# Hybrid layer: feed-forward, gated delta and retention mixing, feed-forward, final norm

A Trainium2 kernel in Tile, and a series of changes to it. Each change is traced through the code, then its result is given.

The kernel keeps 256 tokens of width 2048 in `x` and runs a feed-forward block, a mixer and a second feed-forward block over it, with a norm before each and one at the end. Every large product splits both operands into a high and a low float32r part and sums three matmuls per term in PSUM, while `Stream.take` fetches weight pieces ahead in the order of a fixed plan. In the mixer, generators in the lanes `chains`, `convs` and `side` are stepped by `advance` between units of the big products, and only the front generator of a lane runs. PE, DVE and Activation follow the order in which the code issues their work, so that order fixes what Tile sees as written before read. `evacuated` moves product results to SBUF through the two-slot `pe` ring or a tile of its own, and `until` steps the lanes until a stated condition holds.

## The inputs

The reference program's inputs, by name, type and shape:

~~~text
x: float32 [1, 256, 2048]
positions: int32 [1, 256]
norm_ffn1_w: float32 [1, 2048]
ffn1_w_gate: float32 [1, 2048, 5632]
ffn1_w_up: float32 [1, 2048, 5632]
ffn1_w_down: float32 [1, 5632, 2048]
norm_mix_w: float32 [1, 2048]
w_in: float32 [1, 2048, 8208]
conv_w: float32 [1, 4, 3072]
gdn_a_log: float32 [1, 8]
gdn_dt_bias: float32 [1, 8]
gdn_norm_w: float32 [1, 128]
w_out: float32 [1, 2048, 2048]
norm_ffn2_w: float32 [1, 2048]
ffn2_w_gate: float32 [1, 2048, 5632]
ffn2_w_up: float32 [1, 2048, 5632]
ffn2_w_down: float32 [1, 5632, 2048]
norm_final_w: float32 [2048]
~~~

## The kernel

This version passes the check below. Parts that the changes do not touch are left out, as marked.

~~~python
import math
from collections import deque
from contextlib import ExitStack
from functools import partial
from itertools import islice
import numpy as np
import concourse.bass as bass
import concourse.tile as tile
from concourse import mybir
from concourse._compat import with_exitstack
F32 = mybir.dt.float32
F32R = mybir.dt.float32r
AF = mybir.ActivationFunctionType
ALU = mybir.AluOpType
PSUM = bass.MemoryType.PSUM
P = 128
T = 256
NT = T // P
D = 2048
KD = D // P
FF = 5632
NB = 512
HD = 128
NH = 8
EPS = 1e-6
Q = 32
KEPT = 4
LEAD = 3
PAD = 8
NLEV = 7
HALF = P // 2
LEV0 = 5
B0 = 1 << LEV0
RET_W = NH * HD
O_RQ, O_RK, O_RV, O_RG = 0, RET_W, 2 * RET_W, 3 * RET_W
O_GQ, O_GK, O_GV, O_GZ = (4 * RET_W + i * RET_W for i in range(4))
O_AB = 8 * RET_W
N_IN = 8 * RET_W + 2 * NH
OUT_ORDER = [(4 * i + j, r0 + j) for i, r0 in enumerate((NH, NH + 4, 0, 4)) for j in range(4)]
C_ID = 0
C_U = C_ID + P
C_SL = C_U + P
C_LEV = C_SL + P
C_INVF = C_LEV + (NLEV - LEV0) * HALF
C_DEC = C_INVF + 64
C_END = C_DEC + NH * T
def _constants():
    c = np.zeros((P, C_END), np.float32)
    i = np.arange(P)
    r, s = i[:, None], i[None, :]
    c[:, C_ID:C_ID + P] = r == s
    c[:, C_U:C_U + P] = r <= s
    c[:, C_SL:C_SL + P] = r > s
    def level(k):
        b = 1 << k
        return (r // (2 * b) == s // (2 * b)) & (r % (2 * b) >= b) & (s % (2 * b) < b)
# ... lines 57 to 69 left out
def hybrid_layer(ctx: ExitStack, tc: tile.TileContext, a: dict, out: bass.AP):
    nc = tc.nc
    V, S, G, PE = nc.vector, nc.scalar, nc.gpsimd, nc.tensor
    E = mybir.EngineType
    const = ctx.enter_context(tc.tile_pool(name="const", bufs=1))
    keep = ctx.enter_context(tc.tile_pool(name="keep", bufs=1))
    small = ctx.enter_context(tc.tile_pool(name="small", bufs=2))
    wraw = ctx.enter_context(tc.tile_pool(name="wraw", bufs=4))
    wsp = ctx.enter_context(tc.tile_pool(name="wsp", bufs=4))
    acc = ctx.enter_context(tc.tile_pool(name="acc", bufs=4, space=PSUM))
    mx = ctx.enter_context(tc.tile_pool(name="mx", bufs=2, space=PSUM))
    cv = ctx.enter_context(tc.tile_pool(name="cv", bufs=1, space=PSUM))
    qd = ctx.enter_context(tc.tile_pool(name="qd", bufs=1, space=PSUM))
    x = keep.tile([P, NT, D], F32, name="x")
    xv = a["x"][0].rearrange("(t p) d -> p t d", p=P)
    ident = const.tile([P, P], F32, name="ident")
    nwt = const.tile([P, 3, KD], F32, name="nwt")
    xtv = a["xt"][:, 3 * KD:].rearrange("p (k t) -> p k t", t=T)
    cexp = {}
    for e in (-0.5, 0.5):
        t = const.tile([P, 1], F32, name=f"cexp{'n' if e < 0 else 'p'}")
        V.memset(t, e)
        cexp[e] = t
    S.copy(const.tile([P, 1], F32, name="act"), t)
    zero = small.tile([P, NB], F32, name="junk", bufs=1)
    V.memset(zero, 0.0)
    warm = mx.tile([P, NB], F32, name="mx")
    for n in (NB, NB - P):
        PE.matmul(warm[:, :n], lhsT=zero[:, :P], rhs=zero[:, :n], start=True, stop=True)
    xh = keep.tile([P, KD, T], F32R, name="xh")
    xl = keep.tile([P, KD, T], F32R, name="xl")
    def weight_piece(src, k, n, pool=wsp, both=None):
        raw = wraw.tile([P, k, n], F32, name="raw")
        nc.sync.dma_start(raw, src)
        if both is None:
            both = pool.tile([P, k, n], F32R, name="whi"), pool.tile([P, k, n], F32R, name="wlo")
        hi, lo = both
        S.copy(hi, raw)
        V.tensor_tensor(lo, raw, hi.bitcast(F32), ALU.subtract)
        return hi, lo
    def split(hi, lo, src):
        S.copy(hi, src)
        V.tensor_tensor(lo, src, hi.bitcast(F32), ALU.subtract)
    def triple(o, left, k, t, hi, lo, first, last):
        lh, ll = left(k)
        sh = lh[:, t * P:(t + 1) * P]
        sl = ll[:, t * P:(t + 1) * P]
        PE.matmul(o, lhsT=sh, rhs=hi, start=first, stop=False)
        PE.matmul(o, lhsT=sh, rhs=lo, start=False, stop=False)
        PE.matmul(o, lhsT=sl, rhs=hi, start=False, stop=last)
    def product_pieces(rows, w, c0, sizes=()):
        k, sizes = 0, list(sizes)
        while k < len(rows):
            n = sizes.pop(0) if sizes else 2
            r0 = rows[k][1]
            yield range(k, k + n), w[r0 * P:(r0 + n) * P, c0:c0 + NB].rearrange("(k p) f -> p k f", p=P)
            k += n
    class Stream:
        def __init__(self):
            self.plan, self.ready, self.at, self.lead = [], deque(), 0, 0
        def add(self, w, pieces, pool=None):
            self.plan += [(w, src, len(ks), pool) for ks, src in pieces]
        def take(self, w, n):
            while self.at < len(self.plan) and len(self.ready) <= self.lead:
                name, src, k, pool = self.plan[self.at]
                self.ready.append((name, k, weight_piece(src, k, NB, pools[pool] if pool else wsp)))
                self.at += 1
            name, k, parts = self.ready.popleft()
            assert (name, k) == (w, n)
            return parts
    stream, pools = Stream(), {}
    def whole(w, rows, c0, sizes=()):
        stream.add((w.tensor.name, c0), product_pieces(rows, w, c0, sizes))
    def product_units(left, w, rows, c0, sizes=()):
        accs = [acc.tile([P, NB], F32, name="acc") for _ in range(NT)]
        def units():
            for ks, _ in product_pieces(rows, w, c0, sizes):
                hi, lo = stream.take((w.tensor.name, c0), len(ks))
                for j, k in enumerate(ks):
                    for t in range(NT):
                        triple(accs[t], left, rows[k][0], t, hi[:, j, :], lo[:, j, :], k == 0, k == len(rows) - 1)
                        yield
        return accs, units()
    def staggered_product(left, w, rows, c0, kept):
        accs = [acc.tile([P, NB], F32, name="acc") for _ in range(NT)]
        pieces = list(product_pieces(rows, w, c0))
        split_pieces = {}
        def piece(i, t):
            if t == 0:
                split_pieces[i] = stream.take((w.tensor.name, c0), len(pieces[i][0]))
            hi, lo = split_pieces[i]
            for j, k in enumerate(pieces[i][0]):
                triple(accs[t], left, rows[k][0], t, hi[:, j, :], lo[:, j, :], k == 0, k == len(rows) - 1)
# ... lines 163 to 175 left out
    def do_later():
        while later:
            later.popleft()()
    def beside(units, every=2):
        for i, _ in enumerate(units):
            if (i + 1) % every == 0 and i > 1 and later:
                later.popleft()()
    def product(*args, every=2):
        accs, units = product_units(*args)
        beside(units, every)
        return accs
    def x_left(k):
        return xh[:, k, :], xl[:, k, :]
    def vector_transposed(dst, src):
        dv = dst.rearrange("p n (t c) -> p t n c", t=NT)
        sv = src.rearrange("p t (n c) -> p t n c", c=P)
        def piece(r):
            for q in range(0, P, Q):
                V.transpose(dv[q:q + Q, :, :, r:r + Q], sv[r:r + Q, :, :, q:q + Q])
        return [partial(piece, r) for r in range(0, P, Q)]
    def square_sum(ssq, b, t):
        junk = small.tile([P, NB], F32, name="junk", bufs=1)
        S.activation(junk, x[:, t, b * NB:(b + 1) * NB], AF.Square, accum_out=ssq[:, t, b:b + 1])
    def norm_tile(i, k, xt, early=False):
        w = nwt[:, i, k:k + 1]
        hi, lo = xh[:, k, :], xl[:, k, :]
        if early:
            V.tensor_scalar_mul(hi, xt, w)
        else:
            S.mul(hi, xt, w)
        V.scalar_tensor_tensor(lo, xt, w, hi.bitcast(F32), ALU.mult, ALU.subtract)
    def norm_pair(i, k):
        pt = mx.tile([P, 2, T], F32, name="mx")
        for j in range(2):
            for t in range(NT):
                PE.transpose(pt[:, j, t * P:(t + 1) * P], x[:, t, (k + j) * P:(k + j + 1) * P], ident)
        for j in range(2):
            norm_tile(i, k + j, pt[:, j, :])
    def norm_block(ssq, i, b, xt=None):
        kb = NB // P
        ks = range(b * kb, (b + 1) * kb)
        def squares():
            for t in range(NT):
                square_sum(ssq, b, t)
        if xt is None:
            return [partial(norm_pair, i, k) for k in ks[::2]] + [squares]
        return (vector_transposed(xt, x[:, :, b * NB:(b + 1) * NB]) + [partial(norm_tile, i, k, xt[:, k - ks[0], :]) for k in ks]
                + [squares])
    def power(dst, src, e, w):
        G.tensor_tensor(dst, src, cexp[e][:, 0:1].broadcast_to([P, w]), ALU.pow)
    def row_factor(ssq):
        w = ssq.shape[1]
        r = small.tile([P, w], F32, name="rms")
        V.tensor_reduce(r, ssq, mybir.AxisListType.X, ALU.add)
        V.tensor_scalar(r, r, 1.0 / D, EPS, ALU.mult, ALU.add)
        q = small.tile([P, w], F32, name="rfac")
        power(q, r, -0.5, w)
        return q
    def ffn(idx, factor, after, lead=None):
        wg, wu, wd = a[f"ffn{idx}_w_gate"][0], a[f"ffn{idx}_w_up"][0], a[f"ffn{idx}_w_down"][0]
        nblk, nout = FF // NB, D // NB
        halves = [range(0, (nblk + 1) // 2), range((nblk + 1) // 2, nblk)]
        kb = NB // P
        rf = None
        with (tc.manual_schedule(engines={E.PE, E.DVE, E.Activation}), tc.tile_pool(name=f"ffn{idx}", bufs=1) as hp, tc.tile_pool(name=f"ffe{idx}", bufs=1) as ep,
              tc.tile_pool(name=f"wlast{idx}", bufs=KEPT) as wl):
            pools["last"] = wl
            if idx == 1:
                hp.tile([P, PAD], F32, name="pad")
            hh = hp.tile([P, len(halves[0]) * kb, T], F32R, name="hh")
            hl = hp.tile([P, len(halves[0]) * kb, T], F32R, name="hl")
            def h_left(k):
                return hh[:, k, :], hl[:, k, :]
            for hf in halves:
                rows = [(k, k) for k in range(KD)]
                for i, b in enumerate(hf):
                    u = None
                    if b == 0 and lead:
                        g, gs = product_units(x_left, wg, rows, 0, (1, 1))
                        u, us = product_units(x_left, wu, rows, 0)
                        for k in range(0, KD, 2):
                            lead(k, ep)
                            for units in (gs, us):
                                deque(islice(units, 2 * NT), 0)
                            stream.lead = 1
                        stream.lead = LEAD
                    else:
                        g = product(x_left, wg, rows, b * NB)
                    if rf is None:
                        rf = factor()
                    sg = ep.tile([P, NT, NB], F32, name="sg", bufs=4 - idx)
                    for t in range(NT):
                        S.activation(sg[:, t, :], g[t], AF.Silu, scale=rf[:, t:t + 1])
                    u = u or product(x_left, wu, rows, b * NB)
                    h = ep.tile([P, NT, NB], F32, name="h", bufs=4 - idx)
                    for t in range(NT):
                        V.scalar_tensor_tensor(h[:, t, :], u[t], rf[:, t:t + 1], sg[:, t, :], ALU.mult, ALU.mult)
                    ht = ep.tile([P, kb, T], F32, name="ht")
                    later.extend(vector_transposed(ht, h))
                    for j in range(0, kb, 2):
                        ks = slice(i * kb + j, i * kb + j + 2)
                        later.append(partial(split, hh[:, ks, :], hl[:, ks, :], ht[:, j:j + 2, :]))
                r0 = hf[0] * kb
                rows = [(k, r0 + k) for k in range(len(hf) * kb)]
                last = hf is halves[1]
                for b in range(nout):
                    if last and idx == 2 and b == nout - 1:
                        o = staggered_product(h_left, wd, rows, b * NB, KEPT)
                    else:
                        o = product(h_left, wd, rows, b * NB)
                    for t, ot in enumerate(o):
                        xs = x[:, t, b * NB:(b + 1) * NB]
                        V.scalar_tensor_tensor(xs, ot, 0.5, xs, ALU.mult, ALU.add)
                        if last:
                            after(b, t, ep)
    def rows_of(k0, n):
        return [(k, k0 + k) for k in range(n)]
    def ffn_plan(idx, lead):
        wg, wu, wd = a[f"ffn{idx}_w_gate"][0], a[f"ffn{idx}_w_up"][0], a[f"ffn{idx}_w_down"][0]
        nblk, nout, kb = FF // NB, D // NB, NB // P
        halves = [range(0, (nblk + 1) // 2), range((nblk + 1) // 2, nblk)]
        for hf in halves:
            for b in hf:
                if b == 0 and lead:
                    g = list(product_pieces(rows_of(0, KD), wg, 0, (1, 1)))
                    u = list(product_pieces(rows_of(0, KD), wu, 0))
                    gn, un = (wg.tensor.name, 0), (wu.tensor.name, 0)
                    stream.add(gn, g[:1])
                    g = g[1:]
                    for i in range(len(u)):
                        stream.add(gn, g[i:i + 1])
                        stream.add(un, u[i:i + 1])
                else:
                    whole(wg, rows_of(0, KD), b * NB)
                    whole(wu, rows_of(0, KD), b * NB)
            rows = rows_of(hf[0] * kb, len(hf) * kb)
            for b in range(nout):
                if idx == 2 and hf is halves[1] and b == nout - 1:
                    pieces = list(product_pieces(rows, wd, b * NB))
                    stream.add((wd.tensor.name, b * NB), pieces[:-KEPT])
                    stream.add((wd.tensor.name, b * NB), pieces[-KEPT:], "last")
                else:
                    whole(wd, rows, b * NB)
    def mixer_plan():
        wi, wo = a["w_in"][0], a["w_out"][0]
        half = RET_W // 2
        for c0 in ([O_GK, O_GQ, O_GV, O_GZ, O_RQ] + [o + half for o in (O_GK, O_GQ, O_GV)]
                   + [O_RK, O_GZ + half, O_RV, O_RG] + [o + half for o in (O_RQ, O_RK, O_RV, O_RG)]):
            whole(wi, rows_of(0, KD), c0)
        pair = [list(product_pieces(OUT_ORDER, wo, b * NB)) for b in range(2)]
        n = len(pair[0]) // 4
        for i in range(0, len(pair[0]), n):
            for b in range(2):
                stream.add((wo.tensor.name, b * NB), pair[b][i:i + n])
        for b in range(2, D // NB):
            whole(wo, OUT_ORDER, b * NB)
    ffn_plan(1, True)
    mixer_plan()
    ffn_plan(2, False)
    ssqs = [small.tile([P, NT, D // NB], F32, name=f"ssq{i}", bufs=1) for i in range(4)]
    params = ExitStack()
    par = params.enter_context(tc.tile_pool(name="par", bufs=1))
    cst = par.tile([P, C_DEC - P], F32, name="cst")
    alog = par.tile([P, NH], F32, name="alog")
    dtb = par.tile([P, NH], F32, name="dtb")
    gnw = par.tile([P, HD], F32, name="gnw")
    cw = par.tile([P, 24, 4], F32, name="cw")
    posi = par.tile([P, NT], mybir.dt.int32, name="posi")
    def start(k, pool):
        xt = pool.tile([P, 2, T], F32, name="h", bufs=3)
        if k == 0:
            first = pool.tile([P, 3 * KD + T], F32, name="h", bufs=3)
# ... lines 348 to 367 left out
    def to_mixer(b, t, pool):
        if t == NT - 1:
            later.extend(norm_block(ssqs[1], 1, b, None if b == D // NB - 1 else pool.tile([P, NB // P, T], F32, name="ht")))
    def first_factor():
        for t in range(NT):
            square_sum(ssqs[0], D // NB - 1, t)
        return row_factor(ssqs[0])
    ffn(1, first_factor, to_mixer, start)
    with tc.manual_schedule(engines={E.PE, E.DVE, E.Activation}), tc.tile_pool(name="gd", bufs=1) as gd:
        gd.tile([P, PAD], F32, name="pad")
        def mixed_out(o, b, xt=None):
            for t in range(NT):
                xs = x[:, t, b * NB:(b + 1) * NB]
                V.tensor_tensor(xs, o[t], xs, ALU.add)
            later.extend(norm_block(ssqs[2], 2, b, xt))
# ... lines 383 to 388 left out
    with tc.tile_pool(name="nrm2", bufs=1) as nrm:
        nw = nrm.tile([P, D], F32, name="normw")
# ... lines 391 to 393 left out
        def to_out(b, t, _):
# ... lines 395 to 400 left out
            for c in range(D // NB):
                cs = slice(c * NB, (c + 1) * NB)
                xs = x[:, t, cs]
                if cs.start == tail:
                    V.scalar_tensor_tensor(xs, xs, rf, nw[:, cs], ALU.mult, ALU.mult)
                elif c == 1:
                    S.mul(xs, xs, rf)
                else:
                    V.tensor_scalar_mul(xs, xs, rf)
                nc.sync.dma_start(ov[:, t, cs], xs)
        ffn(2, lambda: row_factor(ssqs[2]), to_out)
def mixer(tc, a, gd, env):
    nc = tc.nc
    V, S, G, PE = nc.vector, nc.scalar, nc.gpsimd, nc.tensor
    x_left, ident, mx, cv, qd, power = (env[k] for k in ("x_left", "ident", "mx", "cv", "qd", "power"))
    product, product_units, weight_piece, split = (env[k] for k in ("product", "product_units", "weight_piece", "split"))
    w_in = a["w_in"][0]
    rows = [(k, k) for k in range(KD)]
    GH = 4
    NG = NH // GH
    GW = GH * HD
    with ExitStack() as ctx:
        rt = ctx.enter_context(tc.tile_pool(name="rt", bufs=1))
        mk = ctx.enter_context(tc.tile_pool(name="mk", bufs=1))
        sm = ctx.enter_context(tc.tile_pool(name="sm", bufs=1))
        pb = ctx.enter_context(tc.tile_pool(name="pb", bufs=2))
        dr = ctx.enter_context(tc.tile_pool(name="dr", bufs=2, space=bass.MemoryType.DRAM))
        cst, alog, dtb, gnw, cw, posi = env["params"]
        def C(o, n=P):
            return cst[:, o - P:o - P + n]
        U, SL = C(C_U), C(C_SL)
        ones = mk.tile([P, 1], F32, name="ones")
        V.memset(ones, 1.0)
        chains, convs, side = deque(), deque(), deque()
        waits = {id(lane): 0 for lane in (chains, convs, side)}
        def advance():
            for lane in (chains, convs, side):
                waits[id(lane)] -= 1
                while waits[id(lane)] <= 0 and lane:
                    n = next(lane[0], None)
                    if n is None:
                        lane.popleft()
                    else:
                        waits[id(lane)] = n
        def run(units):
            for _ in units:
                advance()
        def until(done):
            while not done():
                advance()
        held = set()
        def hold(name):
            while name in held:
                yield 1
            held.add(name)
        rf, pes, read, PES = [], [], set(), 2
        def evacuated(col, dst=None, func=AF.Copy, free=None):
            ps, units = product_units(x_left, w_in, rows, col)
            run(units)
            if dst is None:
                until(lambda: len(pes) < PES or id(pes[-PES]) in read)
                dst = pb.tile([P, NT, NB], F32, name="pe", bufs=PES)
                pes.append(dst)
            else:
                until(free)
                dst = dst()
            for t in range(NT):
                S.activation(dst[:, t, :], ps[t], func, scale=rf[0][:, t:t + 1])
            return dst
        cosT = mk.tile([P, NT, 64], F32, name="cosT")
        sinT = mk.tile([P, NT, 64], F32, name="sinT")
        g = mk.tile([P, NT, NH], F32, name="g")
        g2 = mk.tile([P, 2, NT, NH], F32R, name="g2")
        slr = mk.tile([P, P], F32R, name="slr")
        S.copy(slr, SL)
        beta = mk.tile([P, NT, NH], F32, name="beta")
        eg = mk.tile([P, NT + 1, NH], F32, name="eg")
        kdl = eg[:, NT, :]
        def gates_chain():
            yield 5
            env["do_later"]()
            rf.append(env["row_factor"]())
            src = w_in[:, O_AB:O_AB + 2 * NH].rearrange("(k p) f -> p k f", p=P)
            wab = gd.tile([P, KD, 2, 2 * NH], F32R, name="wab", tag="ml")
            weight_piece(src, KD, 2 * NH, both=(wab[:, :, 0, :], wab[:, :, 1, :]))
            yield 8
            abt = mx.tile([P, 512], F32, name="mx")
            for k in range(KD):
                for i, xk in enumerate(x_left(k)):
                    PE.matmul(abt[:4 * NH, :T], lhsT=wab[:, k].rearrange("p a b -> p (a b)"), rhs=xk,
                              start=k + i == 0, stop=k == KD - 1 and i == 1)
            abc = gd.tile([4 * NH, T], F32, name="abc", tag="st")
            S.copy(abc, abt[:4 * NH, :T])
            yield 2
            ab = mx.tile([P, NT, 4 * NH], F32, name="mx")
            ab2 = sm.tile([P, NT, 4 * NH], F32, name="ab2")
            for t in range(NT):
                PE.transpose(ab[:, t, :], abc[:, t * P:(t + 1) * P], ident[:4 * NH, :4 * NH])
                S.mul(ab2[:, t, :], ab[:, t, :], rf[0][:, t:t + 1])
            yield 4
            sab = sm.tile([P, NT, 2 * NH], F32, name="sab")
            V.tensor_tensor(sab, ab2[:, :, :2 * NH], ab2[:, :, 2 * NH:], ALU.add)
            z = sm.tile([P, NT, NH], F32, name="z")
            for t in range(NT):
                V.tensor_tensor(z[:, t, :], sab[:, t, :NH], dtb, ALU.add)
            az = sm.tile([P, NT, NH], F32, name="az")
            V.scalar_tensor_tensor(az, z, -1.0, z, ALU.mult, ALU.min)
            yield 3
            S.activation(az, az, AF.Exp)
            eb = sm.tile([P, NT, NH], F32, name="eb")
            S.activation(eb, sab[:, :, NH:], AF.Exp, scale=-1.0)
            ea = sm.tile([P, NH], F32, name="ea")
# ... lines 513 to 520 left out
            yield 3
            S.copy(g2[:, 0], g)
            yield 2
            V.tensor_tensor(g2[:, 1], g, g2[:, 0].bitcast(F32), ALU.subtract)
            gp = mx.tile([P, 512], F32, name="mx")
            for c in range(NT):
                PE.matmul(gp[:, c * NH:(c + 1) * NH], lhsT=U, rhs=g[:, c, :], start=True, stop=True)
            PE.matmul(gp[:, NT * NH:(NT + 1) * NH], lhsT=SL, rhs=g[:, 0, :], start=True, stop=True)
            S.activation(eg.rearrange("p a b -> p (a b)"), gp[:, :(NT + 1) * NH], AF.Exp)
        def rotary_chain():
            posf = sm.tile([P, NT], F32, name="posf")
            V.tensor_copy(posf, posi)
            ang = sm.tile([P, NT, 64], F32, name="ang")
            for t in range(NT):
                V.tensor_scalar_mul(ang[:, t, :], C(C_INVF, 64), posf[:, t:t + 1])
            full = 2.0 * math.pi
            parts, rest = [], full
            for _ in range(5):
                f, e = math.frexp(rest)
                parts.append(math.ldexp(math.floor(f * 2 ** 11), e - 11))
                rest -= parts[-1]
            magic = 1.5 * 2 ** 23
            turns = sm.tile([P, NT, 64], F32, name="turns")
            th = sm.tile([P, NT, 64], F32R, name="th")
            tl = sm.tile([P, NT, 64], F32, name="tl")
            for _ in range(2):
                V.tensor_scalar(turns, ang, 1.0 / full, None, ALU.mult)
                V.tensor_scalar(turns, turns, magic, magic, ALU.add, ALU.subtract)
                V.tensor_copy(th, turns)
                V.tensor_tensor(tl, turns, th.bitcast(F32), ALU.subtract)
                for part in parts:
                    yield 4
                    for tx in (th.bitcast(F32), tl):
                        V.scalar_tensor_tensor(ang, tx, -part, ang, ALU.mult, ALU.add)
            yield 2
            V.tensor_scalar(ang, ang, -math.pi, math.pi, ALU.max, ALU.min)
            yield 2
            S.activation(sinT, ang, AF.Sin)
            yield 5
            V.scalar_tensor_tensor(ang, ang, -1.0, ang, ALU.mult, ALU.min)
            V.tensor_scalar(ang, ang, math.pi / 2, None, ALU.add)
            yield 2
            S.activation(cosT, ang, AF.Sin)
        def bc(ap, n=P):
            return ap.unsqueeze(2).broadcast_to([P, ap.shape[1], n])
        def conv_chain(src, ct0, dst):
            yield from hold("y")
            y = pb.tile([P, GH, T], F32, name="y", bufs=1)
            for i in range(0, GH, 2):
                pt = cv.tile([P, 2, T], F32, name="cv")
# ... lines 571 to 587 left out
        def tokens(src, c):
            pt = mx.tile([P, GH, P], F32, name="mx")
            for j in range(GH):
                PE.transpose(pt[:, j, :], src[:, j, c * P:(c + 1) * P], ident)
            return pt
        def square_sums(pt, dst):
            junk = sm.tile([P, P], F32, name="junk")
            for j in range(GH):
                S.activation(junk, pt[:, j, :], AF.Square, accum_out=dst[:, j:j + 1])
        def four(f):
            pt = mx.tile([P, GH, P], F32, name="mx")
            for j in range(GH):
                lhsT, rhs = f(j)
                PE.matmul(pt[:, j, :], lhsT=lhsT, rhs=rhs, start=True, stop=True)
            return pt
        def b4(ap):
            return ap.unsqueeze(1).broadcast_to([P, 4, ap.shape[1]])
        gates, mixed, made = {}, [], []
        def delta_chain(gi, ins):
            hs = gi * GH
            while "vT" not in ins:
                yield 1
            kq, vT = ins["kq"], ins["vT"]
            kT, qT = kq[:, :, 0, :], kq[:, :, 1, :]
            dec = gd.tile([P, GH, NT, P], F32, name="dec")
            for h0 in range(0, GH, 2):
                gu = [gd.tile([P, 4, P], F32R, name="gu", tag="Pm", bufs=2) for _ in range(2)]
                for i in range(8):
                    h, c = hs + h0 + i % 4 // 2, i % 2
                    V.tensor_scalar_mul(gu[i // 4][:, i % 4, :], U, g2[:, i // 4, c, h:h + 1].bitcast(F32))
                yield 4
                dp = mx.tile([P, 4, P], F32, name="mx")
# ... lines 620 to 625 left out
            ss = sm.tile([P, 2, NT * GH], F32, name="ss")
            kd = gd.tile([P, GH, P], F32, name="kd")
# ... lines 628 to 639 left out
            nk = sm.tile([P, NT * GH], F32, name="nk")
            power(nk, ss[:, 0, :], 0.5, NT * GH)
            ck = sm.tile([P, NT, GH], F32, name="ck")
            V.reciprocal(ck, ss[:, 0, :].rearrange("p (a b) -> p a b", a=NT))
            V.tensor_tensor(ck, ck, beta[:, :, hs:hs + GH], ALU.mult)
            vh = gd.tile([P, NT, GH, P], F32, name="vh")
# ... lines 646 to 648 left out
            Nt = gd.tile([P, GH, NT, P], F32, name="Nt")
            At = gd.tile([P, GH, NT, P], F32, name="At")
            for j in range(GH):
                yield 3
                pt = mx.tile([P, NT, 2, P], F32, name="mx")
# ... lines 654 to 662 left out
            def quad(f, m=P):
                pt = qd.tile([P, 4, HALF], F32, name="qd")
                for i in range(4):
                    yield 1
                    lhsT, rhs = f(i)
                    PE.matmul(pt[:m, i, :], lhsT=lhsT, rhs=rhs, start=True, stop=True)
                return pt[:m]
            NM, BS, RS = GH * NT, P // B0, P // (GH * NT * (P // B0))
            BP = NM * BS
            Nd = gd.tile([P, NM, B0], F32, name="Nd", tag="st")
            for q in range(0, P, B0):
                G.tensor_copy(Nd[q:q + B0], Ntf[q:q + B0, :, q:q + B0])
            nd = dr.tile([NM, P, B0], F32, name="nd")
            nc.gpsimd.dma_start(nd.rearrange("m p c -> p m c"), Nd)
            Ub = gd.tile([P, B0, B0], F32, name="Ub", tag="X")
            Yb = gd.tile([P, B0 // RS, B0], F32, name="Yb", tag="Pm", bufs=2)
            G.memset(Yb, 0.0)
            for r in range(RS):
                G.memset(Yb[r * BP:(r + 1) * BP].rearrange("p a c -> p (a c)")[:, r::B0 + RS], 1.0)
            for r in range(RS):
                nc.gpsimd.dma_start(Ub[r * BP:(r + 1) * BP].rearrange("p j c -> p (j c)"),
                                    nd.rearrange("m (b j) c -> (m b) (j c)", j=B0))
            Y = gd.tile([P, NM, P], F32, name="Y")
            G.memset(Y, 0.0)
            yield 28
            for j in range(B0 - 1):
                w, n = B0 - 1 - j, j // RS + 1
                yn = gd.tile([P, 3 * B0], F32, name="yn")
# ... lines 691 to 695 left out
            yd = dr.tile([NM, P, B0], F32, name="yd")
            for r in range(RS):
                nc.gpsimd.dma_start(yd.rearrange("m (b a r) c -> r (m b) a c", b=BS, r=RS)[r], Yb[r * BP:(r + 1) * BP])
            Yd = gd.tile([P, NM, B0], F32, name="Yd", tag="st")
# ... lines 700 to 704 left out
            X = gd.tile([P, NM, P], F32, name="X")
            for sl in quads:
                V.transpose(X[:, sl].rearrange("p i c -> p (i c)"), Y[:, sl].rearrange("p i c -> p (i c)"))
            for lev in range(LEV0, NLEV):
# ... lines 709 to 713 left out
                for sl, Xl in zip(quads, left):
                    pms.append(gd.tile([P, 4, HALF], F32, name="Pm", bufs=2))
# ... lines 716 to 732 left out
            w = gd.tile([P, NT, GH, P], F32, name="w", tag="X")
            o = gd.tile([P, NT, GH, P], F32, name="o", tag="Nt")
            st = gd.tile([P, GH, P], F32, name="st")
# ... lines 736 to 742 left out
            ks = gd.tile([P, GH, P], F32, name="ks", tag="Pm", bufs=2)
# ... lines 744 to 752 left out
            sq = gd.tile([P, NT * GH, P], F32, name="sq", tag="Y")
            S.activation(sq, of, AF.Square)
            yield 3
            so = sm.tile([P, NT * GH], F32, name="so")
# ... lines 757 to 759 left out
            fac = sm.tile([P, NT * GH], F32, name="fac")
# ... lines 761 to 763 left out
            for c in range(NT):
                for j in range(GH):
                    i = c * GH + j
                    mj = zs[:, c, j * HD:(j + 1) * HD]
                    V.scalar_tensor_tensor(mj, of[:, i, :], fac[:, i:i + 1], mj, ALU.mult, ALU.mult)
        def delta_gate(gi):
            gates[gi] = zs = evacuated(O_GZ + gi * GW, partial(mk.tile, [P, NT, NB], F32, name="gate"), AF.Silu,
                                       lambda: gi == 0 or id(gates[0]) in read)
            for c in range(NT):
                zv = zs[:, c, :].rearrange("p (h e) -> p h e", h=GH)
                G.tensor_tensor(zv, zv, gnw.unsqueeze(1).broadcast_to([P, GH, HD]), ALU.mult)
        def delta_products(gi, ins):
            hs, cs = gi * GH, gi * GW
            def kq(part):
                if part == 0:
                    ins["kq"] = gd.tile([P, GH, 2, T], F32, name="kq", bufs=2)
                return ins["kq"][:, :, part, :]
            def vT():
                ins["vT"] = gd.tile([P, GH, T], F32, name="vT", tag="ml")
                return ins["vT"]
            convs.append(conv_chain(evacuated(O_GK + cs), 8 + hs, partial(kq, 0)))
            convs.append(conv_chain(evacuated(O_GQ + cs), hs, partial(kq, 1)))
            convs.append(conv_chain(evacuated(O_GV + cs), 16 + hs, vT))
        def mixed_chain(r0, src, tags):
# ... lines 788 to 791 left out
            if len(tags) == 1:
                both = gd.tile([P, 2, GH, T], F32R, name=f"m{r0}", tag=tags[0], bufs=2)
                parts = both[:, 0], both[:, 1]
            else:
                parts = [gd.tile([P, GH, T], F32R, name=f"m{n}{r0}", tag=tag) for n, tag in zip("hl", tags)]
            mixed.append((r0, *parts))
            for i in range(0, GH, 2):
                yield 4
                pt = mx.tile([P, 2, T], F32, name="mx")
                for j in range(2):
                    for t in range(NT):
                        PE.transpose(pt[:, j, t * P:(t + 1) * P], src[:, t, (i + j) * P:(i + j + 1) * P], ident)
                split(parts[0][:, i:i + 2], parts[1][:, i:i + 2], pt)
            read.add(id(src))
            made.append(r0)
        def rotated_chain(src, dst):
            yield from hold("y")
            r = pb.tile([P, NT, GH, 2, 64], F32, name="y", bufs=1)
            t2 = pb.tile([P, NT, GH, 2, 64], F32, name="sq", bufs=1)
            sv = src.rearrange("p t (h a d) -> p t h a d", h=GH, a=2)
            for t in range(NT):
                cb = cosT[:, t, :].unsqueeze(1).unsqueeze(1).broadcast_to([P, GH, 2, 64])
                sb = sinT[:, t, :].unsqueeze(1).broadcast_to([P, GH, 64])
                G.tensor_tensor(t2[:, t, :, 0, :], sv[:, t, :, 1, :], sb, ALU.mult)
                G.tensor_tensor(t2[:, t, :, 1, :], sv[:, t, :, 0, :], sb, ALU.mult)
                V.tensor_tensor(r[:, t], sv[:, t], cb, ALU.mult)
            read.add(id(src))
            yield 8
            for t in range(NT):
                V.tensor_tensor(r[:, t, :, 0, :], r[:, t, :, 0, :], t2[:, t, :, 0, :], ALU.subtract)
                V.tensor_tensor(r[:, t, :, 1, :], r[:, t, :, 1, :], t2[:, t, :, 1, :], ALU.add)
            yield 6
            rv = r.rearrange("p t h a d -> p t h (a d)")
            for i in range(0, GH, 2):
                pt = mx.tile([P, 2, T], F32, name="mx")
                for j in range(2):
                    for t in range(NT):
                        PE.transpose(pt[:, j, t * P:(t + 1) * P], rv[:, t, i + j, :], ident)
                S.copy(dst[:, i:i + 2, :], pt)
                if i + 2 == GH:
                    held.discard("y")
                yield 2
        def retention_chain(hs, qT, kT, v, gate):
            rd = rt.tile([P, GH, T], F32, name="rd")
            nc.sync.dma_start(rd.rearrange("p h t -> p (h t)"), a["cst"][:, C_DEC + hs * T:C_DEC + (hs + GH) * T])
            o = v.rearrange("p t (h e) -> p t h e", h=GH)
            yield 4
            for j0 in range(0, GH, 2):
                scs = []
                for j in range(j0, j0 + 2):
                    yield 2
                    sc = rt.tile([P, 384], F32, name="sc", bufs=2)
                    pt = mx.tile([P, 512], F32, name="mx")
                    PE.matmul(pt[:, 0:T], lhsT=kT[:, j, 0:P], rhs=qT[:, j, :], start=True, stop=True)
                    PE.matmul(pt[:, T:T + P], lhsT=kT[:, j, P:], rhs=qT[:, j, P:], start=True, stop=True)
                    V.tensor_tensor(sc[:, :T], pt[:, :T], rd[:, j, :], ALU.mult)
                    V.tensor_tensor(sc[:, T:], pt[:, T:T + P], rd[:, j, :P], ALU.mult)
                    scs.append(sc)
                yield 3
                op = mx.tile([P, NT, 2, P], F32, name="mx")
                for j, sc in zip(range(j0, j0 + 2), scs):
                    vj = slice(j * HD, (j + 1) * HD)
                    PE.matmul(op[:, 0, j - j0, :], lhsT=sc[:, 0:P], rhs=v[:, 0, vj], start=True, stop=True)
                    PE.matmul(op[:, 1, j - j0, :], lhsT=sc[:, P:T], rhs=v[:, 0, vj], start=True, stop=False)
                    PE.matmul(op[:, 1, j - j0, :], lhsT=sc[:, T:], rhs=v[:, 1, vj], start=False, stop=True)
                S.copy(o[:, :, j0:j0 + 2], op)
            yield 3
            mv = sm.tile([P, NT * GH, 2], F32, name="mv")
            for t in range(NT):
                yield 3
                for j in range(GH):
                    bs = sm.tile([P, 6], F32, name="bs", bufs=4)
                    V.bn_stats(bs, o[:, t, j, :])
                    V.bn_aggr(mv[:, t * GH + j, :], bs)
            ve = sm.tile([P, NT * GH], F32, name="ve")
            V.tensor_scalar(ve, mv[:, :, 1], EPS, None, ALU.add)
            rs = sm.tile([P, NT * GH], F32, name="rs")
            power(rs, ve, -0.5, NT * GH)
            yield 5
            for t in range(NT):
                yield 2
                for j in range(GH):
                    i = t * GH + j
                    V.tensor_scalar(o[:, t, j, :], o[:, t, j, :], mv[:, i, 0:1], rs[:, i:i + 1],
                                    ALU.subtract, ALU.mult)
            yield 2
            while not gate:
                yield 2
            mg = gate[0]
            for t in range(NT):
                V.tensor_tensor(mg[:, t, :], o[:, t].rearrange("p h e -> p (h e)"), mg[:, t, :], ALU.mult)
            gate.append(None)
            done.append(hs)
        def rotated(col, name):
            src = evacuated(col)
            dst = rt.tile([P, GH, T], F32, name=name)
            side.append(rotated_chain(src, dst))
            return dst
        def retention_products(gi, qT, between=None):
            hs, cs = gi * GH, gi * GW
            kT = rotated(O_RK + cs, "rkT")
            if between:
                between()
            v = evacuated(O_RV + cs, partial(rt.tile, [P, NT, NB], F32, name="rv"), free=lambda: len(done) == gi)
            gate = []
            side.append(retention_chain(hs, qT, kT, v, gate))
            dst = None if gi else partial(rt.tile, [P, NT, NB], F32, name="rg")
            gate.append(evacuated(O_RG + cs, dst, AF.Silu, lambda: True))
            return gate
        done = []
        ins = [{}, {}]
        side.append(rotary_chain())
        chains.append(gates_chain())
        chains.append(delta_chain(0, ins[0]))
        delta_products(0, ins[0])
        delta_gate(0)
        chains.append(mixed_chain(NH, gates[0], ["kq"]))
        q0 = rotated(O_RQ, "rqT")
        delta_products(1, ins[1])
        chains.append(delta_chain(1, ins[1]))
        r0 = retention_products(0, q0, lambda: delta_gate(1))
        chains.append(mixed_chain(NH + GH, gates[1], ["X", "Y"]))
        chains.append(mixed_chain(0, r0, ["At", "Nt"]))
        r1 = retention_products(1, rotated(O_RQ + GW, "rqT"))
        chains.append(mixed_chain(GH, r1, ["vh", "ml"]))
        def m_left(k):
            return tuple(p[:, k % 4, :] for p in mixed[k // 4][1:])
        pair = [product_units(m_left, a["w_out"][0], OUT_ORDER, b * NB) for b in range(2)]
        for i in range(4):
            until(lambda: len(made) > i)
            for b, (o, units) in enumerate(pair):
                part = islice(units, GH * NT)
                if i < 3:
                    run(part)
                    continue
                env["beside"](part, 3)
                env["mixed_out"](o, b, pb.tile([P, NB // P, T], F32, name="y" if b else "sq", bufs=1))
        for b in range(2, D // NB):
            o = product(m_left, a["w_out"][0], OUT_ORDER, b * NB, every=3)
            last = b == D // NB - 1
            env["mixed_out"](o, b, None if last else pb.tile([P, NB // P, T], F32, name="y", bufs=1))
_INS = ["x", "positions", "norm_ffn1_w", "ffn1_w_gate", "ffn1_w_up", "ffn1_w_down", "norm_mix_w", "w_in", "conv_w",
        "gdn_a_log", "gdn_dt_bias", "gdn_norm_w", "w_out", "norm_ffn2_w", "ffn2_w_gate", "ffn2_w_up", "ffn2_w_down",
        "norm_final_w"]
def kernel(**inputs):
# ... lines 937 to 947 left out
    for name, v in host.items():
        arrays[f"in_{name}_dram"] = v
        args[name] = nc.dram_tensor(f"in_{name}_dram", v.shape, mybir.dt.from_np(v.dtype), kind="ExternalInput").ap()
    out = nc.dram_tensor("out_0_dram", (1, T, D), F32, kind="ExternalOutput").ap()
# ... lines 952 to 956 left out
~~~

## The check

Each version is built for the chip and then run in the instruction-level simulator with its race detector on. The run must end, and the outputs must be finite and agree with the reference within bounds. A version can fail by a data race (a PSUM bank conflict among them), a semaphore race, a deadlock, NaN or inf, wrong values, a read of memory that it has not written, or a refusal by the build. The simulator fills memory that was never written with NaN and refuses most reads of bytes that still belong to an earlier tile. Tile gives a tile its slot at its first write; tiles of one tag take their slots in the order in which the code first writes them, while other ready work may be reordered; a deadlock over slots is found when the kernel is built.

## Change 1, to the kernel above

~~~diff
--- before.py
+++ after.py
@@ -36,7 +36,8 @@
 O_GQ, O_GK, O_GV, O_GZ = (4 * RET_W + i * RET_W for i in range(4))
 O_AB = 8 * RET_W
 N_IN = 8 * RET_W + 2 * NH
-OUT_ORDER = [(4 * i + j, r0 + j) for i, r0 in enumerate((NH, NH + 4, 0, 4)) for j in range(4)]
+OUT_GROUPS = (NH, 0, NH + 4, 4)
+OUT_ORDER = [(4 * i + j, r0 + j) for i, r0 in enumerate(OUT_GROUPS) for j in range(4)]
 C_ID = 0
 C_U = C_ID + P
 C_SL = C_U + P
@@ -117,6 +118,11 @@
         PE.matmul(o, lhsT=sh, rhs=hi, start=first, stop=False)
         PE.matmul(o, lhsT=sh, rhs=lo, start=False, stop=False)
         PE.matmul(o, lhsT=sl, rhs=hi, start=False, stop=last)
+    def first_triples(accs, left, k, hi, lo):
+        lh, ll = left(k)
+        for i, (l, w) in enumerate(((lh, hi), (ll, hi), (lh, lo))):
+            for t, o in enumerate(accs):
+                PE.matmul(o, lhsT=l[:, t * P:(t + 1) * P], rhs=w, start=k + i == 0, stop=False)
     def product_pieces(rows, w, c0, sizes=()):
         k, sizes = 0, list(sizes)
         while k < len(rows):
@@ -130,8 +136,10 @@
         def add(self, w, pieces, pool=None):
             self.plan += [(w, src, len(ks), pool) for ks, src in pieces]
         def take(self, w, n):
-            while self.at < len(self.plan) and len(self.ready) <= self.lead:
+            while self.at < len(self.plan):
                 name, src, k, pool = self.plan[self.at]
+                if len(self.ready) > self.lead + (KEPT - 1 if pool else 0):
+                    break
                 self.ready.append((name, k, weight_piece(src, k, NB, pools[pool] if pool else wsp)))
                 self.at += 1
             name, k, parts = self.ready.popleft()
@@ -146,6 +154,11 @@
             for ks, _ in product_pieces(rows, w, c0, sizes):
                 hi, lo = stream.take((w.tensor.name, c0), len(ks))
                 for j, k in enumerate(ks):
+                    if len(ks) == 1:
+                        first_triples(accs, left, k, hi[:, 0, :], lo[:, 0, :])
+                        yield
+                        yield
+                        continue
                     for t in range(NT):
                         triple(accs[t], left, rows[k][0], t, hi[:, j, :], lo[:, j, :], k == 0, k == len(rows) - 1)
                         yield
~~~

The change reorders the groups behind `OUT_ORDER` through `OUT_GROUPS`, issues one-row weight pieces through `first_triples`, and lets `Stream.take` prefetch further for pieces with their own pool. Two things are to be checked: whether each `w_out` row group meets the heads held in the `mixed` entry that `m_left` picks, and whether the pieces fetched ahead fit the slots of `wraw`, `wsp` and `wl`.

`chains` is one deque and `advance` steps only `lane[0]`, so the chains for `NH`, `NH + GH`, `0` and `GH` run in the order of their appends. Each does `mixed.append((r0, *parts))`, which leaves row blocks 8, 12, 0, 4 in `mixed`. `m_left(k)` takes `mixed[k // 4][1:]` and so drops `r0`, while the weight rows come from `OUT_ORDER`, whose blocks are now 8, 0, 12, 4. For `k` of 4 to 7 the heads of block 12 meet weight rows 0 to 3; for 8 to 11 the heads of block 0 meet rows 12 to 15. Eight of the 16 terms in every `w_out` column block pair the wrong operands.

A piece without a pool is fetched only while `ready` holds at most 3, so at most 4 stand in the 4 slots of `wsp`. The pieces with a pool are the `KEPT` last ones, 4 for the 4 slots of `wl`, and `raw` is free after its copy and subtraction. The prefetch fits. Nothing stops the kernel, and `mixed_out` adds mismatched sums to `x`.

Verdict: it gives wrong values.

Result: the version gave wrong values.

~~~text
output 0 (1, 256, 2048): relative error 1.121e+00 (under 2e-2 is asked for); farthest at (0, 173, 467): -80.43545532226562 for 60.44806671142578
~~~

## Change 2, to the kernel above

~~~diff
--- before.py
+++ after.py
@@ -323,10 +323,10 @@
                    + [O_RK, O_GZ + half, O_RV, O_RG] + [o + half for o in (O_RQ, O_RK, O_RV, O_RG)]):
             whole(wi, rows_of(0, KD), c0)
         pair = [list(product_pieces(OUT_ORDER, wo, b * NB)) for b in range(2)]
-        n = len(pair[0]) // 4
-        for i in range(0, len(pair[0]), n):
+        first = 3 * len(pair[0]) // 4
+        for part in (slice(0, first), slice(first, None)):
             for b in range(2):
-                stream.add((wo.tensor.name, b * NB), pair[b][i:i + n])
+                stream.add((wo.tensor.name, b * NB), pair[b][part])
         for b in range(2, D // NB):
             whole(wo, OUT_ORDER, b * NB)
     ffn_plan(1, True)
@@ -602,7 +602,7 @@
             return pt
         def b4(ap):
             return ap.unsqueeze(1).broadcast_to([P, 4, ap.shape[1]])
-        gates, mixed, made = {}, [], []
+        gates, mixed = {}, []
         def delta_chain(gi, ins):
             hs = gi * GH
             while "vT" not in ins:
@@ -675,7 +675,7 @@
             nd = dr.tile([NM, P, B0], F32, name="nd")
             nc.gpsimd.dma_start(nd.rearrange("m p c -> p m c"), Nd)
             Ub = gd.tile([P, B0, B0], F32, name="Ub", tag="X")
-            Yb = gd.tile([P, B0 // RS, B0], F32, name="Yb", tag="Pm", bufs=2)
+            Yb = gd.tile([P, B0 // RS, B0], F32, name="Yb")
             G.memset(Yb, 0.0)
             for r in range(RS):
                 G.memset(Yb[r * BP:(r + 1) * BP].rearrange("p a c -> p (a c)")[:, r::B0 + RS], 1.0)
@@ -803,7 +803,6 @@
                         PE.transpose(pt[:, j, t * P:(t + 1) * P], src[:, t, (i + j) * P:(i + j + 1) * P], ident)
                 split(parts[0][:, i:i + 2], parts[1][:, i:i + 2], pt)
             read.add(id(src))
-            made.append(r0)
         def rotated_chain(src, dst):
             yield from hold("y")
             r = pb.tile([P, NT, GH, 2, 64], F32, name="y", bufs=1)
@@ -834,27 +833,30 @@
         def retention_chain(hs, qT, kT, v, gate):
             rd = rt.tile([P, GH, T], F32, name="rd")
             nc.sync.dma_start(rd.rearrange("p h t -> p (h t)"), a["cst"][:, C_DEC + hs * T:C_DEC + (hs + GH) * T])
-            o = v.rearrange("p t (h e) -> p t h e", h=GH)
             yield 4
-            for j0 in range(0, GH, 2):
-                scs = []
-                for j in range(j0, j0 + 2):
-                    yield 2
-                    sc = rt.tile([P, 384], F32, name="sc", bufs=2)
-                    pt = mx.tile([P, 512], F32, name="mx")
-                    PE.matmul(pt[:, 0:T], lhsT=kT[:, j, 0:P], rhs=qT[:, j, :], start=True, stop=True)
-                    PE.matmul(pt[:, T:T + P], lhsT=kT[:, j, P:], rhs=qT[:, j, P:], start=True, stop=True)
-                    V.tensor_tensor(sc[:, :T], pt[:, :T], rd[:, j, :], ALU.mult)
-                    V.tensor_tensor(sc[:, T:], pt[:, T:T + P], rd[:, j, :P], ALU.mult)
-                    scs.append(sc)
-                yield 3
-                op = mx.tile([P, NT, 2, P], F32, name="mx")
-                for j, sc in zip(range(j0, j0 + 2), scs):
-                    vj = slice(j * HD, (j + 1) * HD)
-                    PE.matmul(op[:, 0, j - j0, :], lhsT=sc[:, 0:P], rhs=v[:, 0, vj], start=True, stop=True)
-                    PE.matmul(op[:, 1, j - j0, :], lhsT=sc[:, P:T], rhs=v[:, 0, vj], start=True, stop=False)
-                    PE.matmul(op[:, 1, j - j0, :], lhsT=sc[:, T:], rhs=v[:, 1, vj], start=False, stop=True)
-                S.copy(o[:, :, j0:j0 + 2], op)
+            scs = []
+            for j in range(GH):
+                yield 2
+                sc = rt.tile([P, 384], F32, name="sc", bufs=4)
+                pt = mx.tile([P, 512], F32, name="mx")
+                PE.matmul(pt[:, 0:T], lhsT=kT[:, j, 0:P], rhs=qT[:, j, :], start=True, stop=True)
+                PE.matmul(pt[:, T:T + P], lhsT=kT[:, j, P:], rhs=qT[:, j, P:], start=True, stop=True)
+                V.tensor_tensor(sc[:, :T], pt[:, :T], rd[:, j, :], ALU.mult)
+                V.tensor_tensor(sc[:, T:], pt[:, T:T + P], rd[:, j, :P], ALU.mult)
+                scs.append(sc)
+            yield 5
+            op = [mx.tile([P, GH, P], F32, name="mx") for _ in range(NT)]
+            o = rt.tile([P, NT, GH, P], F32, name="rd")
+            for j in range(GH):
+                vj = slice(j * HD, (j + 1) * HD)
+                PE.matmul(op[0][:, j, :], lhsT=scs[j][:, 0:P], rhs=v[:, 0, vj], start=True, stop=True)
+            for j in range(GH):
+                vj = slice(j * HD, (j + 1) * HD)
+                PE.matmul(op[1][:, j, :], lhsT=scs[j][:, P:T], rhs=v[:, 0, vj], start=True, stop=False)
+                PE.matmul(op[1][:, j, :], lhsT=scs[j][:, T:], rhs=v[:, 1, vj], start=False, stop=True)
+            for t in range(NT):
+                S.copy(o[:, t], op[t])
+            done.append(hs)
             yield 3
             mv = sm.tile([P, NT * GH, 2], F32, name="mv")
             for t in range(NT):
@@ -881,7 +883,6 @@
             for t in range(NT):
                 V.tensor_tensor(mg[:, t, :], o[:, t].rearrange("p h e -> p (h e)"), mg[:, t, :], ALU.mult)
             gate.append(None)
-            done.append(hs)
         def rotated(col, name):
             src = evacuated(col)
             dst = rt.tile([P, GH, T], F32, name=name)
@@ -895,8 +896,7 @@
             v = evacuated(O_RV + cs, partial(rt.tile, [P, NT, NB], F32, name="rv"), free=lambda: len(done) == gi)
             gate = []
             side.append(retention_chain(hs, qT, kT, v, gate))
-            dst = None if gi else partial(rt.tile, [P, NT, NB], F32, name="rg")
-            gate.append(evacuated(O_RG + cs, dst, AF.Silu, lambda: True))
+            gate.append(evacuated(O_RG + cs, None, AF.Silu))
             return gate
         done = []
         ins = [{}, {}]
@@ -917,15 +917,12 @@
         def m_left(k):
             return tuple(p[:, k % 4, :] for p in mixed[k // 4][1:])
         pair = [product_units(m_left, a["w_out"][0], OUT_ORDER, b * NB) for b in range(2)]
-        for i in range(4):
-            until(lambda: len(made) > i)
-            for b, (o, units) in enumerate(pair):
-                part = islice(units, GH * NT)
-                if i < 3:
-                    run(part)
-                    continue
-                env["beside"](part, 3)
-                env["mixed_out"](o, b, pb.tile([P, NB // P, T], F32, name="y" if b else "sq", bufs=1))
+        for _, units in pair:
+            run(islice(units, 3 * GH * NT))
+        until(lambda: not chains and not convs and not side)
+        for b, (o, units) in enumerate(pair):
+            env["beside"](units, 3)
+            env["mixed_out"](o, b, pb.tile([P, NB // P, T], F32, name="y" if b else "sq", bufs=1))
         for b in range(2, D // NB):
             o = product(m_left, a["w_out"][0], OUT_ORDER, b * NB, every=3)
             last = b == D // NB - 1
~~~

The change reworks `retention_chain`, gives `Yb` its own tag, evacuates both retention gates into `pe`, and issues three `w_out` groups without waiting on `made`. Two things are to be checked: whether the first three `mixed` entries are written before `m_left` is called for them, and whether every wait in `evacuated` on `pes[-PES]` can end with the first gate in that ring.

`advance` steps only `lane[0]`, so in `chains` the mixed chains for `NH`, `NH + GH` and `0` end in that order, each calling its two `split`s before `read.add(id(src))`. The tiles in `pes` are, from 0, three delta sources, RQ, three delta sources, RK, the first gate at 8, then the second RQ, RK and gate at 9, 10 and 11. When 10 is due, `pes[-PES]` with `PES` 2 is entry 8, and `until` steps on until `mixed_chain(0, r0, ["At", "Nt"])` has marked it. Three entries are therefore written before any `w_out` unit. The fourth follows `until(lambda: not chains and not convs and not side)`.

The chain for `0` is appended before `rotated(O_RQ + GW, "rqT")` is called, and `gates[1]` and the sources of `ins[1]` were evacuated earlier, so `chains` can reach it. Its gate passes through the first `retention_chain`, which has only the rotary and two rotated chains ahead of it in `side`. Entries 9 and 11 wait for 7 and 9, both marked by `rotated_chain` in `side`. Entries up to 8 wait for the same entries as in the kernel above. Every wait ends. In `retention_chain`, `done.append(hs)` follows the last matmul that reads `v`, and `o` is first written after the last read of `rd`, whose slot it takes.

Verdict: it passes the check.

Result: the version passed the check.

## Change 3, to the kernel above

~~~diff
--- before.py
+++ after.py
@@ -407,7 +407,7 @@
                     S.mul(xs, xs, rf)
                 else:
                     V.tensor_scalar_mul(xs, xs, rf)
-                nc.sync.dma_start(ov[:, t, cs], xs)
+                (nc.scalar if t and c % 2 else nc.sync).dma_start(ov[:, t, cs], xs)
         ffn(2, lambda: row_factor(ssqs[2]), to_out)
 def mixer(tc, a, gd, env):
     nc = tc.nc
@@ -433,7 +433,9 @@
         V.memset(ones, 1.0)
         chains, convs, side = deque(), deque(), deque()
         waits = {id(lane): 0 for lane in (chains, convs, side)}
+        clock = [0]
         def advance():
+            clock[0] += 1
             for lane in (chains, convs, side):
                 waits[id(lane)] -= 1
                 while waits[id(lane)] <= 0 and lane:
@@ -483,7 +485,7 @@
             src = w_in[:, O_AB:O_AB + 2 * NH].rearrange("(k p) f -> p k f", p=P)
             wab = gd.tile([P, KD, 2, 2 * NH], F32R, name="wab", tag="ml")
             weight_piece(src, KD, 2 * NH, both=(wab[:, :, 0, :], wab[:, :, 1, :]))
-            yield 8
+            yield 10
             abt = mx.tile([P, 512], F32, name="mx")
             for k in range(KD):
                 for i, xk in enumerate(x_left(k)):
@@ -491,7 +493,7 @@
                               start=k + i == 0, stop=k == KD - 1 and i == 1)
             abc = gd.tile([4 * NH, T], F32, name="abc", tag="st")
             S.copy(abc, abt[:4 * NH, :T])
-            yield 2
+            yield 4
             ab = mx.tile([P, NT, 4 * NH], F32, name="mx")
             ab2 = sm.tile([P, NT, 4 * NH], F32, name="ab2")
             for t in range(NT):
@@ -528,6 +530,7 @@
             PE.matmul(gp[:, NT * NH:(NT + 1) * NH], lhsT=SL, rhs=g[:, 0, :], start=True, stop=True)
             S.activation(eg.rearrange("p a b -> p (a b)"), gp[:, :(NT + 1) * NH], AF.Exp)
         def rotary_chain():
+            yield 52
             posf = sm.tile([P, NT], F32, name="posf")
             V.tensor_copy(posf, posi)
             ang = sm.tile([P, NT, 64], F32, name="ang")
~~~

The change sends some output stores through `nc.scalar`, adds a `clock` count to `advance`, lengthens two waits in `gates_chain`, and starts `rotary_chain` 52 steps later. Two things are to be checked: whether `cosT` and `sinT` are written before any `rotated_chain` reads them, and whether each store on `nc.scalar` follows the final write of its `xs` without blocking work that write needs.

`rotary_chain()` is the first entry of `side`, and each `rotated_chain` is appended to the same deque. `advance` calls `next` on `lane[0]` alone and removes it only when it is exhausted. Both `AF.Sin` activations, into `sinT` and `cosT`, are thus issued before the first `rotated_chain` begins, whatever `yield 52` adds. An `evacuated` that needs a source read steps the lanes in `until`, so the delay costs steps only. The longer yields in `gates_chain` come after `rf.append`, and `delta_chain(0, ins[0])` stays behind that chain in `chains`. The slot of `wab` under the tag `ml` goes next to `vT`, which the third `conv_chain` asks for; that chain is appended after three products of 32 units, and `wab` is read during the first of them.

The stores that move are those of `t` 1 with `c` 1 and 3. In each trip the multiply that writes `xs`, on ScalarE or VectorE, stands just above the store, and Tile makes the store wait for it. The multiply depends only on instructions earlier in the code, so ScalarE's queue holds back nothing that it needs. The Trainium skill's DMA page names ACT as an issuer of plain DMAs. The slices `ov[:, t, cs]` are disjoint, so the two queues need no order between them.

Verdict: it passes the check.

Result: the version passed the check.
